# A change to a kernel

A Trainium2 kernel in raw Bass. Each change is traced through the code before it is run; then its result is given, and at the end why.

## The inputs

From the reference program:

~~~python
D_MODEL = 1024
BATCH = 1
SEQ = 512
DEPTH = 1
MIX_WIDTH = D_MODEL
DA_HEADS = 4
DA_QK_DIM = 64
DA_V_DIM = 2 * DA_QK_DIM
DA_WIDTH = DA_HEADS * DA_V_DIM
RET_HEADS = 4
RET_QK_DIM = 64
RET_V_DIM = 2 * RET_QK_DIM
RET_WIDTH = RET_HEADS * RET_V_DIM
Q_BLOCK = 128
RET_CHUNK = 128
EPS = 1e-6
DA_Q_COLS = DA_HEADS * 2 * DA_QK_DIM
DA_K_COLS = DA_HEADS * 2 * DA_QK_DIM
DA_V_COLS = DA_WIDTH
DA_G_COLS = DA_WIDTH
RET_Q_COLS = RET_HEADS * RET_QK_DIM
RET_K_COLS = RET_HEADS * RET_QK_DIM
RET_V_COLS = RET_WIDTH
RET_G_COLS = RET_WIDTH
IN_WIDTH = DA_Q_COLS + DA_K_COLS + DA_V_COLS + DA_G_COLS + RET_Q_COLS + RET_K_COLS + RET_V_COLS + RET_G_COLS
DEPTH_2 = 2
N_MIXERS = 2
N_MLSTM_LAYERS = (DEPTH_2 + N_MIXERS - 1) // N_MIXERS
N_ATTN_LAYERS = DEPTH_2 // N_MIXERS
MLSTM_HEADS = 4
MLSTM_QK_DIM = D_MODEL // (2 * MLSTM_HEADS)
MLSTM_V_DIM = D_MODEL // MLSTM_HEADS
MLSTM_CHUNK = 128
MLSTM_N_GATES = 4 * MLSTM_HEADS
FGATE_BIAS_LO = 3.0
FGATE_BIAS_HI = 6.0
def setup_inputs(seed=0):
    out = dict(first_inputs(seed))
    for name, value in second_inputs(seed + 1).items():
        if name != "x":
            out[name + "_2"] = value
    return out
def setup_inputs(seed=0):
    import zlib
    import numpy as np
    out = dict(_drawn_inputs(seed))
    spreads = {}
    factors = {'q_norm_w': 5.575,
     'k_norm_w': 6.895,
     'lambda_q1': 27.403,
     'lambda_k2': 3.135,
     'subln_w': 5.984,
     'norm_ffn_w_2': 3.168,
     'norm_final_w_2': 8.049,
     'mlstm_norm_w_2': 5.407,
     'attn_sink_2': 64.0,
     'attn_w_in_2': 3.0,
     'attn_w_out_2': 2.986}
    for name, (base, spread) in spreads.items():
        noise = np.random.default_rng([zlib.crc32(name.encode()), seed]).standard_normal(out[name].shape)
        drawn = base * np.exp(spread * noise) if base else spread * noise
        out[name] = __import__('jax').numpy.asarray(drawn.astype(out[name].dtype))
    for name, factor in factors.items():
        out[name] = (out[name] * factor).astype(out[name].dtype)
    return out
~~~

## The kernel

This version passes the check below. Parts that the changes do not touch are left out, as marked.

~~~python
from collections import deque
import concourse.bass as bass
from concourse import mybir
ALU = mybir.AluOpType
ACT = mybir.ActivationFunctionType
F32 = mybir.dt.float32
F32R = mybir.dt.float32r
I32 = mybir.dt.int32
AX_X = mybir.AxisListType.X
S = 512
D = 1024
KT = 8
EPS = 1e-6
NEG = -1e30
LAMBDA_INIT = 0.8 - 0.6 * 1.0
SLOPES = [2.0 ** (-8.0 * (i + 1) / 4) for i in range(4)]
NFR = 25
NFT = 12
NSC = 1400
FH = 11
MAGIC = 12582912.0
C_N1, C_MIX0, C_MIX1, C_FFN0, C_FFN1, C_FIN, C_MLN = 0, 8, 16, 24, 32, 40, 48
C_QN, C_KN, C_SUB, C_BG = 56, 57, 58, 59
C_LAM, C_DEC, C_SINK, NSMALL = 60, 316, 324, 340
K_ID, K_TF, K_TB, K_BAND, K_PERM, K_GS, K_FREQ, K_SGN, NCONST = (
# ... lines 26 to 36 left out
WHEN = {}
def due(toks):
    if isinstance(toks, tuple) and len(toks) == 2 and isinstance(toks[0], str):
        toks = [toks]
# ... lines 41 to 46 left out
class Queue:
    def __init__(self, name):
        self.name, self.items, self.n, self.seen, self.t = name, [], 0, {}, 0.0
    def add(self, fn, after, inc, us=0.1):
        self.t = max(self.t, due(after)) + us
        need = {}
        for k, v in flat(after):
            if self.seen.get(k, 0) < v:
                self.seen[k] = v
                need[k] = v
        self.items.append((list(need.items()), fn, inc))
    def op(self, fn, *after, us=0.1):
        self.n += 1
        self.add(fn, after, (self.name, 1), us)
        WHEN[self.name, self.n] = self.t + 0.07
        return (self.name, self.n)
    def quiet(self, fn, *after, us=0.1):
        self.add(fn, after, None, us)
    def play(self, eng, sems):
        for need, fn, inc in self.items:
            for k, v in need:
                eng.wait_ge(sems[k], v)
            ins = fn(eng)
            if inc:
                ins.then_inc(sems[inc[0]], inc[1])
# ... lines 72 to 74 left out
    def take(self):
        assert self.q, "no free buffer"
        return self.q.popleft()
    def put(self, i, *toks):
        self.q.append((i, flat(toks)))
# ... lines 80 to 114 left out
def blocks_kernel(nc, A, out):
    WHEN.clear()
    soon = deque()
    PE, AC, DV, PO, SP = Queue("pe"), Queue("ac"), Queue("dv"), Queue("po"), Queue("sp")
    def sb(name, shape, dt=F32):
        return nc.alloc_sbuf_tensor(name, shape, dt)
    XT = sb("XT", [128, KT, S])
    XH = sb("XH", [128, KT, S], F32R)
    XL = sb("XL", [128, KT, S], F32R)
    RB = sb("RB", [128, S])
    ACC = sb("ACC", [128, S])
    RAW = sb("RAW", [128, 2, 2048])
    WH = sb("WH", [128, 2, 2048], F32R)
    WL = sb("WL", [128, 2, 2048], F32R)
    CO = sb("CO", [128, NCONST])
    SM = sb("SM", [128, NSMALL])
    G = sb("G", [128, KT, S])
    at, _ = nc.bump_sbuf(4 * 4 * 258 * 4)
    VV = nc.alloc_sbuf_tensor_at("VV", [128, 4 * 4 * 258], F32R, offset=at)
    VF = nc.alloc_sbuf_tensor_at("VF", [128, 4 * 4 * 258], F32, offset=at)
    at, _ = nc.bump_sbuf(NFR * S * 4)
    FR = nc.alloc_sbuf_tensor_at("FR", [128, NFR, S], F32R, offset=at)
    FP = nc.alloc_sbuf_tensor_at("FP", [128, NFR, S], F32, offset=at)
    FT = sb("FT", [128, NFT, S])
    STR = sb("STR", [128, 896])
    ONE = sb("ONE", [128, 128])
    MH = sb("MH", [128, 32])
    SC = sb("SC", [128, NSC])
    PS = nc.alloc_psum_tensor("PS", [128, 8, 512], F32)
    sems = {k: nc.alloc_semaphore("s_" + k) for k in ("pe", "ac", "dv", "po", "sp")}
    def dsem(name):
        sems[name] = nc.alloc_semaphore("d_" + name)
        return name
    bank, fr, ft = Free(8), Free(NFR), Free(NFT)
    cols = [0]
    def sc(n=1):
        at = cols[0]
        cols[0] += n
        assert cols[0] <= NSC
        return SC[:, at:at + n]
    def act(o, i, f, *after, scale=1.0, bias=None, accum=None):
        us = 0.1 + 0.00083 * width(o) + (0 if accum is None else 0.19)
        if bias is None:
            return AC.op(lambda e: e.activation(o, i, f, scale=scale) if accum is None else
                         e.activation(o, i, f, scale=scale, accum_out=accum), *after, us=us)
        return AC.op(lambda e: e.activation(o, i, f, scale=scale, bias=bias) if accum is None else
                     e.activation(o, i, f, scale=scale, bias=bias, accum_out=accum), *after, us=us)
    def copy(o, i, *after, scale=1.0):
        return act(o, i, ACT.Copy, *after, scale=scale)
    def dve_us(o):
        return 0.07 + 0.00104 * width(o)
    def tt(o, a, b, op, *after, q=DV):
        us = dve_us(o) if q is DV else 0.3 + 0.165 * width(o)
        return q.op(lambda e: e.tensor_tensor(o, a, b, op), *after, us=us)
    def ts(o, a, s1, op0, *after, s2=None, op1=None, q=DV):
        if op1 is None:
            return q.op(lambda e: e.tensor_scalar(o, a, s1, None, op0), *after, us=dve_us(o))
        return q.op(lambda e: e.tensor_scalar(o, a, s1, s2, op0, op1), *after, us=dve_us(o))
    def stt(o, a, s, b, op0, op1, *after):
        return DV.op(lambda e: e.scalar_tensor_tensor(out=o, in0=a, scalar=s, in1=b, op0=op0, op1=op1), *after,
                     us=dve_us(o))
    def mm(o, l, r, start, stop, *after, last=None):
        f = lambda e: e.matmul(o, l, r, start=start, stop=stop, skip_group_check=True)
        us = 0.00042 * width(o)
        if stop if last is None else last:
            return PE.op(f, *after, us=us)
        PE.quiet(f, *after, us=us)
        return None
    def mm3(o, L, R, start, stop, *after, last=None):
        mm(o, L[0], R[0], start, False, *after, last=False)
        mm(o, L[0], R[1], False, False, last=False)
        return mm(o, L[1], R[0], False, stop, last=last)
    def mm4(o, l, r, start, stop, *after, last=None, us=None):
        f = lambda e: e.matmul(o, l, r, start=start, stop=stop, skip_group_check=True)
        us = 4 * 0.00042 * width(o) if us is None else us
        if stop if last is None else last:
            return PE.op(f, *after, us=us)
        PE.quiet(f, *after, us=us)
        return None
    def tr(o, i, ident, *after, last=True):
        f = lambda e: e.transpose(o, i, ident)
        if last:
            return PE.op(f, *after, us=0.11)
        PE.quiet(f, *after, us=0.11)
        return None
    def split(src, h, l, *after):
        th = copy(h, src, *after)
        tl = tt(l, src, h.bitcast(F32), ALU.subtract, *after, th)
        return [th, tl]
    IDN = CO[:, K_ID:K_ID + 128]
    def load(dst, src, name, *after):
        s = dsem(name)
        SP.add(lambda e: e.dma_start(dst, src), after, (s, 16), 0.1)
# ... lines 208 to 215 stand in the diff
        chunks.append((A["w_in"][{"g": 0, "a": 4, "q": 6, "r": 10, "v": 12}[c[0]] + int(c[1])], 8, 256))
    for c in range(4):
        chunks.append((A["w_out"][c], 8, 256))
    chunks.append((A["m_gate"][0], 8, 128))
    M_ORDER = ("q0", "v0", "q1", "v1", "g0", "q2", "v2", "g1", "q3", "v3", "g2", "g3")
    for c in M_ORDER:
        chunks.append((A["m_in"][3 * int(c[1]) + "gvq".index(c[0])], 8, 256))
    for c in range(4):
        chunks.append((A["m_out"][c], 8, 256))
    def ffn_chunks(l):
        for half in range(2):
            for j in range(FH):
                chunks.append((A["f_in"][l * 22 + half * FH + j], 8, 256))
            for dp in range(4):
                n = (l * 2 + half) * 4 + dp
# ... lines 231 to 237 stand in the diff
    ffn_chunks(1)
# ... lines 239 to 274 stand in the diff
            w_at[0] += 1
    w_next = [0]
    def w_use(ahead=True):
        j = w_next[0]
        w_next[0] += 1
        for i in (j, j + 1) if ahead else (j,):
            if i < len(chunks) and w_split[i] is None:
                w_prep(i)
# ... lines 283 to 294 stand in the diff
    xs = [None] * KT
    st = {"x": [t_x[d // 2] for d in range(KT)], "xfree": None, "acc_read": None, "rb_read": None, "acc": None}
    def prep_tile(d, wcol):
        prep_square(d)
        if wcol != C_FIN:
            prep_parts(d, wcol)
    def prep_square(d):
        x = XT[:, d, :]
        if d == 0:
            st["acc"] = act(ACC[:, :], x, ACT.Square, st["x"][d], st["acc_read"])
        else:
            b, fb = ft.take()
            t = act(FT[:, b, :], x, ACT.Square, st["x"][d], fb)
            st["acc"] = tt(ACC[:, :], ACC[:, :], FT[:, b, :], ALU.add, t, st["acc"])
            ft.put(b, st["acc"])
# ... lines 310 to 317 stand in the diff
    def norm_col():
        b, fb = bank.take()
        for i in range(4):
            t = mm(PS[:, b, i:i + 1], ACC[:, i * 128:(i + 1) * 128], ONE[:, 0:1], True, True,
                   st["acc"], fb, t_one, last=(i == 3))
        st["acc_read"] = t
        m, rc = sc(4), sc(4)
        t = ts(m, PS[:, b, 0:4], 1.0 / D, ALU.mult, t, s2=EPS, op1=ALU.add)
        bank.put(b, t)
        st["rc"], st["rct"] = rc, rpow(rc, m, 4, t)
    def spread(b, col, tok, fb):
        for i in range(4):
            t = tr(PS[:, b, i * 128:(i + 1) * 128], col(i), IDN, tok, fb, t_co, last=(i == 3))
        return t
    def norm_bcast():
        b, fb = bank.take()
        rc = st["rc"]
        t = spread(b, lambda i: rc[:, i:i + 1].to_broadcast([128, 128]), st["rct"], fb)
        st["rbt"] = copy(RB[:, :], PS[:, b, :], t, st["rb_read"])
        bank.put(b, st["rbt"])
    def proj_fm(h, l, wt, c0, b, fb):
        for k in range(KT):
            yield [wt[k], xs[k], fb]
            t = mm3(PS[:, b, :], (h[:, k, c0:c0 + 128], l[:, k, c0:c0 + 128]), (XH[:, k, :], XL[:, k, :]),
                    k == 0, k == KT - 1, wt[k], xs[k], fb)
        st["pt"] = t
    def proj_tm(h, l, wt, i, b, fb):
        for k in range(KT):
            if k % 2 == 0:
                yield [wt[k], xs[k], fb]
            t = mm3(PS[:, b, 0:256], (XH[:, k, i * 128:(i + 1) * 128], XL[:, k, i * 128:(i + 1) * 128]),
                    (h[:, k, 0:256], l[:, k, 0:256]), k == 0, k == KT - 1, wt[k], xs[k], fb)
# ... lines 350 to 352 left out
        later.append([n, fn])
    def tick():
        for x in later:
            x[0] -= 1
        for x in [x for x in later if x[0] <= 0]:
            later.remove(x)
            x[1]()
    def drain():
        while later:
            tick()
    def fm_tile(h, l, wt, c0):
        b, fb = bank.take()
        yield from proj_fm(h, l, wt, c0, b, fb)
# ... lines 366 to 377 stand in the diff
    def gate_tile(b, t, g, func):
        t1 = tt(G[:, g, :], PS[:, b, :], RB[:, :], ALU.mult, t, st["rbt"], st.get(("g", g)))
        bank.put(b, t1)
        st["rb_read"] = t1
        ready["g", g] = act(G[:, g, :], G[:, g, :], func, t1)
    VT = VF[:, 0:4096].rearrange("p (a i n) -> p a i n", a=2, i=4)
    def block1_proj():
        for c in B_ORDER:
            n = int(c[1])
            if c[0] == "a":
                yield from vproj("va", n)
                if n == 1:
                    small1()
# ... lines 391 to 393 left out
            elif c[0] == "q":
                while len(fr.q) < 4 + 2 * held[0]:
                    yield None
                j, h, l, wt = w_use()
                for u in range(2):
                    yield from fm_tile(h, l, wt, u * 128)
# ... lines 400 to 404 left out
            elif c[0] == "g":
                j, h, l, wt = w_use()
                for u in range(2):
                    yield from fm_tile(h, l, wt, u * 128)
                    gate_tile(st["pb"], st["pt"], 2 * n + u, ACT.Silu)
                w_done[j] = st["pt"]
            else:
                while len(fr.q) < 4 + 2 * held[0]:
                    yield None
                j, h, l, wt = w_use()
                for u in range(2):
                    fh, f1 = fr.take()
                    fl, f2 = fr.take()
                    yield from fm_tile(h, l, wt, u * 128)
                    b, t = st["pb"], st["pt"]
                    f, ff = ft.take()
                    t1 = stt(FT[:, f, :], PS[:, b, :], 1.0 if n == 0 else 0.125, RB[:, :], ALU.mult, ALU.mult, t, st["rbt"], ff)
                    bank.put(b, t1)
                    st["rb_read"] = t1
                    tk = split(FT[:, f, :], FR[:, fh, :], FR[:, fl, :], t1, f1, f2)
                    ft.put(f, tk)
                    ready["rqk", n, u] = (fh, fl, tk)
# ... lines 427 to 429 left out
        st["xfree"] = st["pt"]
    def qk_step2(hd, u, got):
        w8, tw8 = ready["w8"]
        x = qk_norm2(got, (w8[:, hd:hd + 1], tw8) if u == 0 else (SM[:, C_KN:C_KN + 1], t_sm))
# ... lines 434 to 439 left out
    def vproj(name, c):
        toks = []
        j, h, l, wt = w_use()
        if name == "va" and c == 0:
            bs = [bank.take() for _ in range(4)]
            for k in range(KT):
                yield [wt[k], xs[k]]
                for i, (b, fb) in enumerate(bs):
                    t = mm3(PS[:, b, 0:256], (XH[:, k, i * 128:(i + 1) * 128], XL[:, k, i * 128:(i + 1) * 128]),
                            (h[:, k, 0:256], l[:, k, 0:256]), k == 0, k == KT - 1, wt[k], xs[k], fb)
            norm_col()
            for i, (b, fb) in enumerate(bs):
                toks.append(v_out(b, t, VT[:, 0, i, 0:256], i))
# ... lines 453 to 463 left out
        t1 = copy(o, PS[:, b, 0:256], t, st["rct"], scale=st["rc"][:, i:i + 1])
# ... lines 465 to 467 left out
    def qk_norm1(b, t):
        f, ff = ft.take()
        q, qf = ft.take()
        t1 = copy(FT[:, f, :], PS[:, b, :], t, ff)
        t2 = act(FT[:, q, :], PS[:, b, :], ACT.Square, t, qf)
        bank.put(b, t1, t2)
        return f, t1, q, t2
    def qk_norm2(got, w):
        f, t1, q, t2 = got
        b, fb = bank.take()
# ... lines 478 to 483 left out
        rc = st["rc"].unsqueeze(2).to_broadcast([128, 4, 2])
# ... lines 485 to 493 left out
    def qk_norm3(x):
        f, t1, n, t, w = x
        b, fb = bank.take()
# ... lines 497 to 502 left out
        tk = split(FT[:, f, :], FR[:, fh, :], FR[:, fl, :], t, f1, f2)
        ft.put(f, tk)
        return fh, fl, tk
    def small1():
# ... lines 507 to 510 left out
        ta = tt(p1, a(0), a(1), ALU.mult, t0)
        tb = tt(p2, a(2), a(3), ALU.mult, t0)
        ta = DV.op(lambda e: e.reduce_sum(l1, p1, AX_X), ta)
        tb = DV.op(lambda e: e.reduce_sum(l2, p2, AX_X), tb)
        ta = act(e1, l1, ACT.Exp, ta)
# ... lines 516 to 537 left out
    def log_sigmoid(o, x, tmp, *after):
# ... lines 539 to 545 left out
        t2 = ts(v, u, -1.0, ALU.add, t)
        yield [tl, t2]
        t2 = tt(nx, y, v, ALU.subtract, t2, tl)
        t2 = tt(y, nx, w, ALU.add, t2, tl)
        yield [t2]
        t3 = ts(ax, x, 0.0, ALU.min, t2, *after)
# ... lines 552 to 557 left out
    def diff_heads():
        w0, wf = fr.take_run(4)
# ... lines 560 to 617 left out
        s1, s2 = {}, {}
# ... lines 619 to 650 left out
        q, qf = ft.take()
        t2 = act(FT[:, q, :], PS[:, b, :], ACT.Square, t, qf)
# ... lines 653 to 659 left out
        q, t2, t1, g = x
        b, fb = bank.take()
# ... lines 662 to 669 left out
        p, t, t1, g, _ = x
        b, fb = bank.take()
# ... lines 672 to 675 left out
    def ret_heads():
# ... lines 677 to 684 left out
        last, strip = [st["bias_read"], ef], {}
# ... lines 686 to 693 left out
        for n in range(len(items) + 3):
# ... lines 695 to 718 left out
            if k >= 0:
# ... lines 720 to 727 left out
                x, tk = got.pop(k)
# ... lines 729 to 751 left out
    def out_proj(next_w):
        mt = {}
        def parts(k):
            (a, fa), (b, fb) = fr.take(), fr.take()
            tk = split(G[:, k, :], FR[:, a, :], FR[:, b, :], ready["mix", k], fa, fb)
# ... lines 757 to 765 left out
        def piece(c, cur, k, u):
            j, h, l, wt, bs, todo = cur
            b, fb = bs[u]
            ma, mb, tk = mt[k]
# ... lines 770 to 781 left out
        while two[0][5] or two[1][5]:
# ... lines 783 to 791 left out
            while len(mt) < KT and ("mix", len(mt)) in ready and due(ready["mix", len(mt)]) <= PE.t:
# ... lines 793 to 795 left out
            if not two[c][5]:
                w_done[two[c][0]] = t
                if c == 0:
                    w_prep(two[0][0] + 2)
                adds()
        assert w_split[two[0][0] + 2] is not None
        for c in (2, 3):
            x = w_use()
            cur = [*x, [bank.take(), bank.take()], None]
            for u in range(2):
                for k in range(KT):
# ... lines 807 to 810 left out
        for a, b, tk in mt.values():
            fr.put(a, t)
            fr.put(b, t)
        for k in range(KT):
            ready.pop(("mix", k))
            ready.pop(("mixl", k), None)
    def add_tile(d, b, t, next_w):
        x = XT[:, d, :]
        tx = tt(x, x, PS[:, b, :], ALU.add, t, st["x"][d], xs[d])
        bank.put(b, tx)
        st["x"][d] = tx
        if next_w is not None:
            prep_tile(d, next_w)
    def ffn(l, next_w, at_mid=None):
        first = True
        for half in range(2):
            hid = []
            hf = [(fr.take(), fr.take()) for _ in range(FH)]
            for f in range(FH):
                j, h, lo, wt = w_use()
                bg, fg = bank.take()
                for _ in proj_fm(h, lo, wt, 0, bg, fg):
                    pass
                tg = st["pt"]
                if first:
                    norm_col()
                bu, fu = bank.take()
                for _ in proj_fm(h, lo, wt, 128, bu, fu):
# ... lines 839 to 846 left out
                u, fu_ = ft.take()
                t1 = tt(FT[:, a, :], PS[:, bg, :], RB[:, :], ALU.mult, tg, st["rbt"], fa)
                t2 = act(FT[:, s, :], FT[:, a, :], ACT.Silu, t1, fs)
                t3 = tt(FT[:, u, :], PS[:, bu, :], RB[:, :], ALU.mult, tu, st["rbt"], fu_)
                st["rb_read"] = t3
                bank.put(bg, t1)
                bank.put(bu, t3)
                t4 = tt(FT[:, a, :], FT[:, s, :], FT[:, u, :], ALU.mult, t2, t3)
                ft.put(s, t4)
                ft.put(u, t4)
                (hh, f1), (hl, f2) = hf[f]
                tk = split(FT[:, a, :], FR[:, hh, :], FR[:, hl, :], t4, f1, f2)
                ft.put(a, tk)
# ... lines 860 to 866 stand in the diff
                    j, h, lo, wt = w_use()
                    for u, (b, fb) in enumerate((b0, b1)):
                        for k in range(nk):
                            hh, hl, tk = hid[k0 + k]
                            t = mm3(PS[:, b, :], (h[:, k, u * 128:u * 128 + 128], lo[:, k, u * 128:u * 128 + 128]),
                                    (FR[:, hh, :], FR[:, hl, :]), k0 + k == 0, k0 + k == FH - 1, wt[k], tk, fb,
                                    last=(k == nk - 1))
                        if nk == 5:
                            add_tile(2 * dp + u, b, t, next_w if half == 1 else None)
                    w_done[j] = t
# ... lines 877 to 885 stand in the diff
        b, tp = ready.pop("mgate")
        T = [ft.take() for _ in range(8)]
        F = [FT[:, x[0], :] for x in T]
        fr_ = [x[1] for x in T]
        t = tt(F[0], PS[:, b, :], RB[:, :], ALU.mult, tp, st["rbt"], fr_)
        st["rb_read"] = t
        bank.put(b, t)
        t = ts(F[0], F[0], SM[:, C_BG:C_BG + 1], ALU.add, t, t_sm)
        yield [t]
        tl = yield from log_sigmoid(F[7], F[0], F[1:7], t, fr_)
        yield [tl]
        ones = ONE[64:96, 0:1].to_broadcast([32, S])
        ones2 = ONE[96:128, 0:1].to_broadcast([32, S])
        B, Aa, M, NM, m = F[1], F[2], F[3], F[4], F[5]
        ta = DV.op(lambda e: e.tensor_tensor_scan(B[0:32, :], ones, F[7][64:96, :], 0.0, ALU.mult, ALU.add), tl, t_one, us=0.6)
        yield [ta]
        tb = DV.op(lambda e: e.tensor_tensor_scan(B[32:64, ::-1], ones2, F[7][96:128, ::-1], 0.0, ALU.mult, ALU.add), tl, t_one, us=0.6)
        yield [tb]
        t = tt(Aa[0:64, :], F[0][0:64, :], B[0:64, :], ALU.subtract, ta, tb)
        ta = DV.op(lambda e: e.tensor_tensor_scan(M[0:32, :], Aa[0:32, :], Aa[0:32, :], 0.0, ALU.max, ALU.max), t, us=0.6)
        yield [ta]
        tb = DV.op(lambda e: e.tensor_tensor_scan(M[32:64, ::-1], Aa[32:64, ::-1], Aa[32:64, ::-1], 0.0, ALU.max, ALU.max), t, us=0.6)
        yield [tb]
        t1 = ts(NM[0:64, :], M[0:64, :], -1.0, ALU.mult, ta, tb)
        t2 = tt(m[0:64, :], B[0:64, :], M[0:64, :], ALU.add, ta, tb)
        t2 = act(m[0:64, :], m[0:64, :], ACT.Exp, t2, scale=-1.0)
        acol, ecol = sc(256), sc(256)
        yield [t1, t2]
        ncol = sc(256)
        b2, f2 = bank.take()
        for i in range(4):
            c = slice(i * 128, i * 128 + 128)
            t3 = tr(PS[:, b2, i * 64:i * 64 + 64], NM[0:64, c], CO[0:64, K_ID:K_ID + 64], t1, f2, t_co, last=(i == 3))
        tc = DV.op(lambda e: e.tensor_copy(ncol, PS[:, b2, 0:256]), t3)
        bank.put(b2, tc)
        b1, f1 = bank.take()
        for i in range(4):
            c = slice(i * 128, i * 128 + 128)
            tr(PS[:, b1, i * 64:i * 64 + 64], Aa[0:64, c], CO[0:64, K_ID:K_ID + 64], t, f1, t_co, last=False)
        for i in range(4):
            c = slice(i * 128, i * 128 + 128)
            t3 = tr(PS[:, b1, 256 + i * 64:256 + i * 64 + 64], m[0:64, c], CO[0:64, K_ID:K_ID + 64], t2, last=(i == 3))
        ta = DV.op(lambda e: e.tensor_copy(acol, PS[:, b1, 0:256]), t3)
        tb = DV.op(lambda e: e.tensor_copy(ecol, PS[:, b1, 256:512]), t3)
        bank.put(b1, ta, tb)
        for i in range(8):
            ft.put(T[i][0], t, t1, t3, tl, ta)
        ready["mg"] = (acol, ecol, [ta, tb], ncol, tc)
    def m_proj():
        j, h, l, wt = w_use()
        yield from fm_tile(h, l, wt, 0)
        bg, tg = st["pb"], st["pt"]
        w_done[j] = tg
        norm_col()
        vv_free = st["vv_free"]
        V = VF[:, :].rearrange("p (s i n) -> p s i n", s=4, i=4)
        tv = DV.op(lambda e: e.memset(V[:, :, :, 256:258], 1.0), vv_free)
        for c in M_ORDER:
            hd = int(c[1])
            if c[0] == "g":
                j, h, l, wt = w_use()
                for u in range(2):
                    yield from fm_tile(h, l, wt, u * 128)
# ... lines 949 to 951 left out
                    ready["g", g] = ts(G[:, g, :], G[:, g, :], SM[:, C_MLN + g:C_MLN + g + 1], ALU.mult, ready["g", g], t_sm)
                w_done[j] = t
                continue
            if c[0] == "v":
                j, h, l, wt = w_use()
                toks = [tv]
                for i in range(4):
                    b, fb = bank.take()
                    yield from proj_tm(h, l, wt, i, b, fb)
# ... lines 961 to 970 left out
            j, h, l, wt = w_use()
            got = [(fr.take(), fr.take()) for _ in range(2)]
            for u in range(2):
# ... lines 974 to 979 left out
                if u == 1:
                    t1 = copy(FR[:, fh, :], PS[:, b, :], t, f1)
                    t2 = tt(FR[:, fl, :], PS[:, b, :], FR[:, fh, :].bitcast(F32), ALU.subtract, t1, t, f2)
                    bank.put(b, t1, t2)
                    tk = [t1, t2]
                else:
                    f, ff = ft.take()
# ... lines 987 to 989 left out
                    tk = split(FT[:, f, :], FR[:, fh, :], FR[:, fl, :], t1, f1, f2)
# ... lines 991 to 994 left out
    def m_heads():
# ... lines 996 to 999 left out
        def rows(hd):
            nmb = []
            for d in range(2):
# ... lines 1003 to 1005 left out
                f, ff = ft.take()
# ... lines 1007 to 1010 left out
        def part(hd, kt):
# ... lines 1012 to 1017 left out
            rd = []
# ... lines 1019 to 1046 left out
        def outp(hd, i):
# ... lines 1048 to 1050 left out
            for d in range(2):
                b, fb = bank.take()
                ks = range(0, i + 1) if d == 0 else range(i, 4)
                for kt in ks:
                    gb, tk = x["gtok"][d, kt]
                    t = mm4(PS[:, b, 0:258], FP[:, gb, c], V[:, hd, kt, :], kt == ks[0], kt == ks[-1], tk, ready["mv", hd], fb)
                dn, rn, ng = sc(), sc(), sc()
# ... lines 1058 to 1062 left out
            f, ff = ft.take()
            (b0, r0, t0), (b1, r1, t1) = res
            ta = ts(FT[:, f, 0:256], PS[:, b0, 0:256], r0, ALU.mult, t0, ff)
# ... lines 1066 to 1069 left out
            t2 = act(FT[:, f, 256:512], FT[:, f, 0:256], ACT.Square, tb, ff, accum=ss)
            t2 = ts(me, ss, 1.0 / 256, ALU.mult, t2, s2=EPS, op1=ALU.add)
            t2 = rpow(pw, me, 1, t2)
# ... lines 1073 to 1082 left out
        for hd in range(4):
# ... lines 1084 to 1098 left out
            for i in range(4):
                g = H[hd]["gtok"]
                yield [g[d, kt][1] for d in range(2) for kt in (range(0, i + 1) if d == 0 else range(i, 4))]
                n1 = outp(hd, i)
# ... lines 1103 to 1109 left out
    def m_turn(hd, i, f, tok):
# ... lines 1111 to 1113 left out
        b, fb = bank.take()
        for u in range(2):
            t = tr(PS[:, b, u * 128:(u + 1) * 128], FT[:, f, u * 128:(u + 1) * 128], IDN, tok, fb, t_co, last=(u == 1))
        ft.put(f, t)
        g0 = 2 * hd
        o = G[:, g0:g0 + 2, i * 128:(i + 1) * 128]
        t = tt(o, PS[:, b, 0:256].rearrange("p (u n) -> p u n", u=2), o, ALU.mult, t, ready["g", g0], ready["g", g0 + 1])
# ... lines 1121 to 1125 left out
    def a_rope_tables():
        T = [ft.take() for _ in range(4)]
        ci, cs = ft.take()
        si, ss = ft.take()
        F = [FT[:, x[0], :] for x in T]
        free = [x[1] for x in T] + [cs, ss]
        pi = F[3].bitcast(I32)
        s = dsem("pos")
        SP.add(lambda e: e.dma_start(pi, A["pos"]), [free], (s, 16))
        t = DV.op(lambda e: e.tensor_copy(F[0], pi), (s, 16), free)
        t = ts(F[0], F[0], CO[:, K_FREQ:K_FREQ + 1], ALU.mult, t, t_co)
        t = ts(F[1], F[0], 0.15915494309189535, ALU.mult, t, s2=MAGIC, op1=ALU.add)
        t = ts(F[1], F[1], -MAGIC, ALU.add, t)
        c1, c2 = 6.28125, 0.0019350051879882812
        c3 = 6.283185307179586 - c1 - c2
        t = stt(F[0], F[1], -c1, F[0], ALU.mult, ALU.add, t)
        t = stt(F[0], F[1], -c2, F[0], ALU.mult, ALU.add, t)
        t = stt(F[0], F[1], -c3, F[0], ALU.mult, ALU.add, t)
        t = ts(F[0], F[0], 3.1415925, ALU.min, t, s2=-3.1415925, op1=ALU.max)
        ta = act(FT[:, si, :], F[0], ACT.Sin, t)
        tb = act(F[2], F[0], ACT.Sin, t, scale=0.5)
        ta = ts(FT[:, si, :], FT[:, si, :], CO[:, K_SGN:K_SGN + 1], ALU.mult, ta, t_co)
        tb = tt(F[1], F[2], F[2], ALU.mult, tb)
        tb = ts(FT[:, ci, :], F[1], -2.0, ALU.mult, tb, s2=1.0, op1=ALU.add)
        for x in T:
            ft.put(x[0], ta, tb)
        ready["rope"] = (ci, si, [ta, tb])
    def rope(b, t, scale):
        f, ff = ft.take()
        g, gf = ft.take()
        if "rope_r" not in ready:
            ci, si, tr_ = ready["rope"]
            ready["rope_r"] = st["rb_read"] = [
                tt(FT[:, x, :], FT[:, x, :], RB[:, :], ALU.mult, tr_, st["rbt"]) for x in (ci, si)]
        t1 = copy(FT[:, f, :], PS[:, b, :], t, ff, scale=scale)
        bank.put(b, t1)
        return f, g, gf, t1
    def rope2(x):
        f, g, gf, t1 = x
        ci, si, _ = ready["rope"]
        tr_ = ready["rope_r"]
        b, fb = bank.take()
        t2 = mm(PS[:, b, :], CO[:, K_PERM:K_PERM + 128], FT[:, f, :], True, True, t1, fb, t_co)
        ta = tt(FT[:, g, :], PS[:, b, :], FT[:, si, :], ALU.mult, t2, tr_, gf)
        bank.put(b, ta)
        tb = tt(FT[:, f, :], FT[:, f, :], FT[:, ci, :], ALU.mult, t2, tr_, t1)
        tb = tt(FT[:, f, :], FT[:, f, :], FT[:, g, :], ALU.add, ta, tb)
# ... lines 1173 to 1175 left out
        tk = split(FT[:, f, :], FR[:, fh, :], FR[:, fl, :], tb, f1, f2)
        ft.put(f, tk)
        st["rope_read"] = [ta, tb]
        return fh, fl, tk
    def a_proj():
        V = VF[:, 0:1024].rearrange("p (i n) -> p i n", i=4)
        nsk = sc(16)
        ready["nsk"] = (nsk, ts(nsk, SM[:, C_SINK:C_SINK + 16], -1.0, ALU.mult, t_sm))
        def finish(key, u, x):
            ready.setdefault(key + ("l",), []).append(rope2(x))
            held[0] -= 1
            if u == 1:
                ready[key] = ready[key + ("l",)]
# ... lines 1189 to 1195 stand in the diff
                for i in range(4):
                    b, fb = bank.take()
                    yield from proj_tm(h, l, wt, i, b, fb)
                    t = st["pt"]
                    r = st["rc"][:, i:i + 1]
                    t1 = copy(V[:, i, :], PS[:, b, 0:256], t, st["rct"], st["vv_free"], scale=r)
                    bank.put(b, t1)
                    toks.append(t1)
                    if i % 2:
                        tick()
                w_done[j] = t
                ready["av"] = toks
                continue
# ... lines 1209 to 1211 left out
            for u in range(2):
                yield from fm_tile(h, l, wt, u * 128)
                b, t = st["pb"], st["pt"]
                if c == 0 and u == 0:
                    norm_col()
# ... lines 1217 to 1224 left out
        st["xfree"] = t
# ... lines 1226 to 1228 left out
    def a_heads():
        V = VF[:, 0:1024].rearrange("p (i n) -> p i n", i=4)
        p0, pf = fr.take_run(8)
        pfree = [pf, pf]
        nsk, tns = ready["nsk"]
        items = [(pr, qb, ab) for pr in range(4) for qb in range(4) for ab in range(2)]
        def stage1(n):
            pr, qb, ab = items[n]
            m = pr // 2
            k0, k1 = max(qb - 1, 0), min(qb + 2, 4)
            W = (k1 - k0) * 128
            mo = K_BAND + (128 if qb == 0 else 0)
            mask = CO[:, mo:mo + W]
# ... lines 1242 to 1248 stand in the diff
                b, fb = bank.take()
                qq = slice(qb * 128, qb * 128 + 128)
# ... lines 1251 to 1273 stand in the diff
            toks = []
            for g in range(2):
                b, fb = bank.take()
                for k in range(W // 128):
                    t = tr(PS[:, b, k * 128:(k + 1) * 128], FT[:, S_[g], k * 128:(k + 1) * 128], IDN, tw[g], fb, t_co,
                           last=(k == W // 128 - 1))
                ft.put(S_[g], t)
                tk = copy(FP[:, x0 + g, 0:W], PS[:, b, 0:W], t, pfree[n // 2 % 2])
                toks.append(tk)
                bank.put(b, tk)
            return toks, W
        hold = {}
        def stage4(n, ptok, W):
# ... lines 1287 to 1292 left out
            nk = W // 128
            for k in range(nk):
                kc = slice(k * 128, k * 128 + 128)
                for u in range(2):
                    x = p0 + 4 * (n // 2 % 2) + 2 * u
                    t = mm4(PS[64 * u:64 * u + 64, b, 0:256], V[:, k0 + k, (2 * m + u) * 64:(2 * m + u) * 64 + 64],
                            FP[:, x:x + 2, kc], k == 0, k == nk - 1, ptok, hold[0], ready["av"], fb,
                            last=(u == 1 and k == nk - 1), us=0.22)
            pfree[n // 2 % 2] = t
            o = G[:, 2 * pr:2 * pr + 2, qb * 128:(qb + 1) * 128]
            t1 = copy(o, PS[:, b, 0:256].rearrange("p (g n) -> p g n", g=2), t, st["g", 2 * pr], st["g", 2 * pr + 1])
# ... lines 1304 to 1313 left out
        s1, s2, s3 = {}, {}, {}
        for n in range(len(items) + 3):
# ... lines 1316 to 1320 left out
            if n - 1 in s1:
                s2[n - 1] = stage2(*s1.pop(n - 1))
            if n - 3 in s3:
                yield s3[n - 3][0]
                stage4(n - 3, *s3.pop(n - 3))
            if n - 2 in s2:
                yield s2[n - 2][2]
                s3[n - 2] = stage3(n - 2, *s2.pop(n - 2))
        for i in range(8):
            fr.put(p0 + i, st["apv"])
        for x in ready["ak",]:
            fr.put(x[0], st["apv"])
            fr.put(x[1], st["apv"])
# ... lines 1334 to 1339 stand in the diff
            yield None
        st["fr_kept"] = 8
        yield from diff_heads()
        yield from ret_heads()
    def chain(*gens):
        for g in gens:
            yield from g
    weave(chain(block1_proj(), out_proj(C_MIX0)), side1(), PE, bank, soon)
    for g in range(8):
        ready.pop(("g", g))
    cols[0] = 0
    weave(chain(m_proj(), out_proj(C_FFN0)), m_heads(), PE, bank, soon)
    cols[0] = 0
    ffn(0, C_MIX1, a_rope_tables)
# ... lines 1354 to 1375 stand in the diff
        @block.vector
        def _(e):
            DV.play(e, sems)
        @block.gpsimd
        def _(e):
            PO.play(e, sems)
        @block.tensor
        def _(e):
            PE.play(e, sems)
def lay_out(inputs):
    import numpy as np
    f = np.float32
    a = {k: np.asarray(v) for k, v in inputs.items()}
# ... lines 1389 to 1415 left out
    for l in range(2):
        for half in range(2):
            w = fo[l][half * 1408:(half + 1) * 1408]
            oa.append(pack(w[:768], list(range(8))))
            ob.append(pack(w[768:], list(range(8))))
# ... lines 1421 to 1424 left out
    small = np.concatenate([
# ... lines 1426 to 1430 left out
    assert small.shape == (128, NSMALL)
# ... lines 1432 to 1434 left out
    tf = np.where(q >= p, 0.0, NEG)
    tb = np.where(q <= p, 0.0, NEG)
    band = np.concatenate([np.where(q >= p, 0.0, -NEG), np.zeros((128, 128)), np.where(q <= p, 0.0, -NEG)], axis=1)
# ... lines 1438 to 1480 left out
~~~

## The check

Each version is built for the chip and then run in the instruction-level simulator with its race detector on. The run must end, and the outputs must be finite and agree with the reference within bounds. A version can fail by a data race, a semaphore race, a deadlock, NaN or inf, wrong values, a read of memory that it has not written, or a refusal by the build. The simulator fills memory that was never written with NaN and refuses most reads of bytes that still belong to an earlier tile.

## Change 1, to the kernel above

~~~diff
--- before.py
+++ after.py
@@ -208,8 +208,6 @@
         WHEN[s, 16] = SP.t + 3.0
         return (s, 16)
     xv = A["xT"].rearrange("(k p) s -> p k s", p=128)
-    t_sm = load(SM[:, :], A["small"], "sm")
-    t_x = [load(XT[:, 2 * i:2 * i + 2, :], xv[:, 2 * i:2 * i + 2, :], f"x{i}") for i in range(1)]
     chunks = []
     B_ORDER = ("a0", "a1", "q0", "g0", "q1", "g1", "q2", "v0", "q3", "v1", "r0", "r1", "g2", "g3")
     for c in B_ORDER:
@@ -231,7 +229,8 @@
                 chunks.append((A["f_oa"][n], 6, 256))
                 chunks.append((A["f_ob"][n], 5, 256))
     ffn_chunks(0)
-    for c in range(6):
+    A_ORDER = (0, 2, 1, 3, 4, 5)
+    for c in A_ORDER:
         chunks.append((A["a_in"][c], 8, 256))
     for c in range(4):
         chunks.append((A["a_out"][c], 8, 256))
@@ -239,36 +238,28 @@
     wd = [dsem("w0"), dsem("w1")]
     w_split = [None] * len(chunks)
     w_done = [None] * len(chunks)
-    w_at, w_part = [0], {}
+    w_at = [0]
     def w_load(j):
         ap, nk, wdt = chunks[j]
         dst = RAW[:, j % 2, 0:nk * wdt]
         after = w_split[j - 2][-1] if j >= 2 else None
-        if j == 0:
-            half = nk * wdt // 2
-            SP.add(lambda e: e.dma_start(dst[:, 0:half], ap[:, 0:half]), [], (wd[0], 16), 1.5)
-            WHEN[wd[0], 16] = SP.t + 2.0
-            return
-        tok = (wd[j % 2], 16 * (j // 2 + 1))
+        tok = (wd[j % 2], 16 * ((j + 1) // 2))
         SP.add(lambda e: e.dma_start(dst, ap), [after], (wd[j % 2], 16), 3.0)
         WHEN[tok] = SP.t + 2.0
-    def w_prep(j, halves=(0, 1)):
+    def w_prep(j):
         while w_at[0] < min(j + 2, len(chunks)):
             if w_at[0] >= 2 and w_split[w_at[0] - 2] is None:
                 break
             w_load(w_at[0])
             w_at[0] += 1
         ap, nk, wdt = chunks[j]
-        toks = w_part.pop(j, [])
+        toks = []
         n0 = (nk + 1) // 2
         free = w_done[j - 2] if j >= 2 else None
-        for a, b in [((0, n0), (n0, nk))[i] for i in halves]:
+        for a, b in ((0, n0), (n0, nk)):
             r = RAW[:, j % 2, a * wdt:b * wdt]
-            here = w0b if j == 0 and a else (wd[j % 2], 16 * (j // 2 + 1))
-            toks.append(split(r, WH[:, j % 2, a * wdt:b * wdt], WL[:, j % 2, a * wdt:b * wdt], here, free))
-        if 1 not in halves:
-            w_part[j] = toks
-            return
+            toks.append(split(r, WH[:, j % 2, a * wdt:b * wdt], WL[:, j % 2, a * wdt:b * wdt],
+                              (wd[j % 2], 16 * ((j + 1) // 2)), free))
         w_split[j] = toks
         if w_at[0] == j + 2 and w_at[0] < len(chunks):
             w_load(w_at[0])
@@ -283,12 +274,15 @@
         ap, nk, wdt = chunks[j]
         h = WH[:, j % 2, 0:nk * wdt].rearrange("p (k n) -> p k n", n=wdt)
         l = WL[:, j % 2, 0:nk * wdt].rearrange("p (k n) -> p k n", n=wdt)
-        n0 = (nk + 1) // 2
-        return j, h, l, [w_split[j][0 if k < n0 else 1] for k in range(nk)]
-    w_load(0)
-    t_x += [load(XT[:, 2 * i:2 * i + 2, :], xv[:, 2 * i:2 * i + 2, :], f"x{i}") for i in range(1, 2)]
-    w0b = load(RAW[:, 0, 1024:2048], chunks[0][0][:, 1024:2048], "w0b")
-    t_x += [load(XT[:, 2 * i:2 * i + 2, :], xv[:, 2 * i:2 * i + 2, :], f"x{i}") for i in range(2, 4)]
+        return j, h, l, [w_split[j][k * len(w_split[j]) // nk] for k in range(nk)]
+    t_x, t_w0, t_n1 = [], [], None
+    for i in range(4):
+        part = slice(512 * i, 512 * i + 512)
+        t_x.append(load(XT[:, 2 * i:2 * i + 2, :], xv[:, 2 * i:2 * i + 2, :], f"x{i}"))
+        t_w0.append(load(RAW[:, 0, part], chunks[0][0][:, part], f"w0{i}"))
+        if i == 0:
+            t_n1 = load(SM[:, 0:8], A["small"][:, 0:8], "n1")
+    t_sm = load(SM[:, 8:NSMALL], A["small"][:, 8:NSMALL], "sm")
     w_load(1)
     w_at[0] = 2
     t_co = load(CO[:, :], A["const"], "co")
@@ -310,8 +304,9 @@
     def prep_parts(d, wcol):
         w = SM[:, wcol + d:wcol + d + 1]
         x = XT[:, d, :]
-        h = copy(XH[:, d, :], x, st["x"][d], t_sm, st["xfree"], scale=w)
-        l = stt(XL[:, d, :], x, w, XH[:, d, :].bitcast(F32), ALU.mult, ALU.subtract, h, st["x"][d], t_sm, st["xfree"])
+        tw = t_n1 if wcol == C_N1 else t_sm
+        h = copy(XH[:, d, :], x, st["x"][d], tw, st["xfree"], scale=w)
+        l = stt(XL[:, d, :], x, w, XH[:, d, :].bitcast(F32), ALU.mult, ALU.subtract, h, st["x"][d], tw, st["xfree"])
         xs[d] = [h, l]
     def rpow(o, i, n, *after):
         return tt(o, i, MH[:, 0:n], ALU.pow, *after, t_mh, q=PO)
@@ -366,12 +361,18 @@
         st["pb"] = b
     t_one = DV.op(lambda e: e.memset(ONE[:, :], 1.0))
     t_mh = PO.op(lambda e: e.memset(MH[:, :], -0.5))
+    def warm_up():
+        b, fb = bank.take()
+        for i in range(16):
+            t = mm(PS[:, b, 0:128], ONE[:, :], ONE[:, :], True, True, t_one, fb, last=(i == 15))
+        bank.put(b, t)
     def prep_all(wcol):
-        w_prep(0, (0,))
-        for d in range(KT):
-            prep_parts(d, wcol)
-            if d == 2:
-                w_prep(0, (1,))
+        w_split[0] = []
+        for i in range(4):
+            part = slice(512 * i, 512 * i + 512)
+            w_split[0].append(split(RAW[:, 0, part], WH[:, 0, part], WL[:, 0, part], t_w0[i]))
+            prep_parts(2 * i, wcol)
+            prep_parts(2 * i + 1, wcol)
         for d in range(KT):
             prep_square(d)
     ready = {}
@@ -860,7 +861,7 @@
                 hid.append((hh, hl, tk))
             if half == 1:
                 st["xfree"] = tu
-            for dp in range(4):
+            for dp in range(3 if half == 1 and next_w == C_FIN else 4):
                 b0, b1 = bank.take(), bank.take()
                 k0 = 0
                 for nk in (6, 5):
@@ -877,9 +878,65 @@
                     k0 += nk
                 if half == 1 and dp == 1 and at_mid is not None:
                     at_mid()
+            if half == 1 and next_w == C_FIN:
+                last_pair(hid)
+                return
             for hh, hl, tk in hid:
                 fr.put(hh, t)
                 fr.put(hl, t)
+    def last_pair(hid):
+        YT, oo = G, out.rearrange("(k p) s -> p k s", p=128)
+        cw = lambda d: SM[:, C_FIN + d:C_FIN + d + 1]
+        tm = [copy(YT[:, d, :], XT[:, d, :], st["x"][d], t_sm, st["g", d], scale=cw(d)) for d in range(6)]
+        ws = [w_use(), w_use()]
+        bs = [bank.take(), bank.take()]
+        bn = [bank.take() for _ in range(2)]
+        sq = [ft.take() for _ in range(2)]
+        so = dsem("out")
+        half = [slice(0, 256), slice(256, 512)]
+        quarter = [slice(128 * i, 128 * i + 128) for i in range(4)]
+        sqt, mul = {}, {}
+        def tile(th, u, ks):
+            c, (b, fb) = half[th], bs[u]
+            for k in ks:
+                j, h, lo, wt = ws[k // 6]
+                hh, hl, tk = hid[k]
+                t = mm3(PS[:, b, c], (h[:, k % 6, u * 128:u * 128 + 128], lo[:, k % 6, u * 128:u * 128 + 128]),
+                        (FR[:, hh, c], FR[:, hl, c]), k == 0, k == FH - 1, wt[k % 6], tk, fb, last=(k == ks[-1]))
+            if k == FH - 1:
+                x = XT[:, 6 + u, c]
+                t = tt(x, x, PS[:, b, c], ALU.add, t, st["x"][6 + u], xs[6 + u])
+                q, qf = sq[u]
+                sqt[th, u] = act(FT[:, q, c], x, ACT.Square, t, qf)
+                mul[th, u] = copy(YT[:, 6 + u, c], x, t, t_sm, st["g", 6 + u], scale=cw(6 + u))
+        def sums(th):
+            (b, fb), rc, m = bn[th], sc(2), sc(2)
+            for i in range(2):
+                mm(PS[:, b, i:i + 1], ACC[:, quarter[2 * th + i]], ONE[:, 0:1], i == 0, False, st["acc"], fb, t_one, last=False)
+            for u in range(2):
+                for i in range(2):
+                    t = mm(PS[:, b, i:i + 1], FT[:, sq[u][0], quarter[2 * th + i]], ONE[:, 0:1], False, u == 1, sqt[th, u],
+                           last=(u == 1 and i == 1))
+            t = ts(m, PS[:, b, 0:2], 1.0 / D, ALU.mult, t, s2=EPS, op1=ALU.add)
+            return rc, rpow(rc, m, 2, t)
+        def store(th, rc, t):
+            b, c = bn[th][0], half[th]
+            for i in range(2):
+                t2 = tr(PS[:, b, 128 + 128 * i:256 + 128 * i], rc[:, i:i + 1].to_broadcast([128, 128]), IDN, t, t_co, last=(i == 1))
+            for lo, hi in ((0, 4), (4, 6), (6, 8)):
+                y = YT[:, lo:hi, c]
+                r = PS[:, b, 128:384].unsqueeze(1).to_broadcast([128, hi - lo, 256])
+                t3 = tt(y, y, r, ALU.mult, t2, tm, [mul[th, 0], mul[th, 1]] if hi == 8 else None)
+                SP.add(lambda e, y=y, lo=lo, hi=hi: e.dma_start(oo[:, lo:hi, c], y), [t3], (so, 16))
+        every = list(range(FH))
+        tile(0, 0, every)
+        tile(0, 1, every)
+        tile(1, 0, every)
+        n0 = sums(0)
+        tile(1, 1, every[:6])
+        store(0, *n0)
+        tile(1, 1, every[6:])
+        store(1, *sums(1))
     def m_gates():
         while "mgate" not in ready:
             yield None
@@ -1189,7 +1246,7 @@
         def roped(key, u, x):
             held[0] += 1
             soon.append((x[3], lambda: finish(key, u, x)))
-        for c in range(6):
+        for c in A_ORDER:
             j, h, l, wt = w_use()
             if c == 1:
                 toks = []
@@ -1242,7 +1299,7 @@
             kh, kl, tk_ = ready["ak",][m]
             p = slice(64 * ab, 64 * ab + 64)
             hq = (2 * m + ab) * 4 + (pr % 2) * 2
-            mx, nm, es, sm, dn, rd = [sc(2) for _ in range(6)]
+            nm, sm, rd = [sc(2) for _ in range(3)]
             S_, t1 = [], []
             for g in range(2):
                 qh, ql, tq = ready["aq", pr][g]
@@ -1251,23 +1308,22 @@
                 t = mm3(PS[:, b, 0:W], (FR[p, qh, qq], FR[p, ql, qq]),
                         (FR[p, kh, k0 * 128:k1 * 128], FR[p, kl, k0 * 128:k1 * 128]), True, True, tq, tk_, fb)
                 s, sf = ft.take()
-                o_, i_, a_ = FT[:, s, 0:W], PS[:, b, 0:W], mx[:, g:g + 1]
-                x = DV.op(lambda e, o_=o_, i_=i_, a_=a_: e.tensor_tensor_reduce(
-                    out=o_, in0=i_, in1=mask, scale=1.0, scalar=-NEG, op0=ALU.add, op1=ALU.min, accum_out=a_), t, sf, t_co, us=0.45)
+                sink = nsk[:, hq + g:hq + g + 1]
+                y = PO.op(lambda e, o_=FT[:, s, W:W + 1], i_=sink: e.tensor_copy(o_, i_), tns, sf, us=0.3)
+                o_, i_, a_ = FT[:, s, 0:W], PS[:, b, 0:W], nm[:, g:g + 1]
+                x = DV.op(lambda e, o_=o_, i_=i_, a_=a_, sink=sink: e.tensor_tensor_reduce(
+                    out=o_, in0=i_, in1=mask, scale=1.0, scalar=sink, op0=ALU.add, op1=ALU.min, accum_out=a_),
+                    t, sf, t_co, tns, us=0.45)
                 bank.put(b, x)
                 S_.append(s)
-                t1.append(x)
-            t2 = tt(nm, mx, nsk[:, hq:hq + 2], ALU.min, t1, tns)
-            ta = tt(es, nm, nsk[:, hq:hq + 2], ALU.subtract, t2, tns)
+                t1.append([x, y])
             if qb == 3 and ab == 1:
                 st["aq_last", pr] = t
-            return S_, W, nm, sm, es, dn, rd, t1, t2, ta
-        def stage2(S_, W, nm, sm, es, dn, rd, t1, t2, ta):
-            t3 = [act(FT[:, S_[g], 0:W], FT[:, S_[g], 0:W], ACT.Exp, t2, t1, scale=-1.0, bias=nm[:, g:g + 1],
+            return S_, W, nm, sm, rd, t1
+        def stage2(S_, W, nm, sm, rd, t1):
+            t3 = [act(FT[:, S_[g], 0:W + 1], FT[:, S_[g], 0:W + 1], ACT.Exp, t1[g], scale=-1.0, bias=nm[:, g:g + 1],
                       accum=sm[:, g:g + 1]) for g in range(2)]
-            t4 = act(es, es, ACT.Exp, ta)
-            t = tt(dn, sm, es, ALU.add, t3, t4)
-            t = DV.op(lambda e: e.reciprocal(rd, dn), t)
+            t = DV.op(lambda e: e.reciprocal(rd, sm), t3)
             return S_, W, [ts(FT[:, S_[g], 0:W], FT[:, S_[g], 0:W], rd[:, g:g + 1], ALU.mult, t, t3) for g in range(2)]
         def stage3(n, S_, W, tw):
             x0 = p0 + 4 * (n // 2 % 2) + 2 * (n % 2)
@@ -1334,6 +1390,7 @@
         ci, si, _ = ready["rope"]
         ft.put(ci, st["rope_read"])
         ft.put(si, st["rope_read"])
+    warm_up()
     prep_all(C_N1)
     def side1():
         while "lam" not in ready:
@@ -1354,22 +1411,12 @@
     cols[0] = 0
     weave(chain(a_proj(), out_proj(C_FFN1)), a_heads(), PE, bank, soon)
     ffn(1, C_FIN)
-    norm_col()
-    rc = st["rc"]
-    b, fb = bank.take()
-    t = spread(b, lambda i: rc[:, i:i + 1].to_broadcast([128, 128]), st["rct"], fb)
-    oo = out.rearrange("(k p) s -> p k s", p=128)
-    so = dsem("out")
-    for d in range(KT):
-        f, ff = ft.take()
-        t1 = stt(FT[:, f, :], XT[:, d, :], SM[:, C_FIN + d:C_FIN + d + 1], PS[:, b, :], ALU.mult, ALU.mult, t, st["x"][d], ff)
-        SP.add(lambda e, d=d, f=f: e.dma_start(oo[:, d, :], FT[:, f, :]), [t1], (so, 16))
     assert w_next[0] == len(chunks)
     with nc.Block() as block:
         @block.sync
         def _(e):
             SP.play(e, sems)
-            e.wait_ge(sems["out"], 16 * KT)
+            e.wait_ge(sems["out"], 16 * 6)
         @block.scalar
         def _(e):
             AC.play(e, sems)
~~~

### Trace

1. The hunks in order.
 - Loads: the early `t_sm` and `t_x` go. `A_ORDER` reorders the `a_in` chunks.
 - `w_load`/`w_prep`: chunk 0 leaves `wd[0]`, and token values become `16 * ((j + 1) // 2)`.
 - `w_use`: the wait index becomes `k * len(...) // nk`. Chunk 0 arrives in four quarters on new semaphores, and SM in two loads, `n1` and `sm`.
 - `prep_parts`: waits `t_n1` for `C_N1`.
 - `warm_up`: 16 matmuls into one bank. `prep_all` splits chunk 0 in quarters.
 - `ffn`: the last pair of output tiles goes to `last_pair`, with four banks, two FT slots, G as output buffer and semaphore `out`.
 - `a_proj`: loop order.
 - `a_heads`: the sink becomes the reduce's start value and an extra FT column W.
 - Tail: the old final norm goes; the wait becomes 16 * 6.

2. Do weight semaphore values match? `w_load(0)` is never called, and `w_load(1)` then `w_at[0] = 2` follow.
 - j=1 is the first increment of `w1`, token 16*(2//2)=16.
 - j=2 is the first of `w0`, 16*(3//2)=16.
 - j=3 gives 32, j=4 gives 32, j=5 gives 48.
 - The n-th increment is always 16n. Reloading a half waits `w_split[j - 2][-1]`, which follows the previous load's data, so one semaphore never has two loads in flight.

3. Is chunk 0 split before use, and is RAW half 0 safe? `load(RAW[:, 0, part], ...)` has names `w00` to `w03`, distinct from `w0` and `w1`. `prep_all` appends four splits, each after `t_w0[i]`. The first `w_use` finds `w_split[0]` a list and calls `w_prep(1)`, which issues `w_load(2)` after `w_split[0][-1]`. That token holds ACT and DVE counts of the fourth split, and the earlier three have lower counts on the same queues. The Trainium skill states that ScalarE and VectorE queues are strict FIFO, and a count at that value contains the earlier increments. `w_load(3)` follows `w_split[1][-1]`.

4. Does the wait index pick the right split? With length 4 and nk=8, k//2 is right because a quarter is 512 = two k of 256. With length 2: nk=8 switches at k=4, nk=6 at k=3, nk=5 at k=3 (6//5=1), all equal to `n0`. Closed.

5. SM columns 0:8 come from `n1`, 8:340 from `sm`. `C_N1` is 0, so `wcol + d` is 0..7 with `tw = t_n1`. Every other printed use starts at 8 or later and waits `t_sm`. Nothing reads unloaded bytes there.

6. `warm_up` reads ONE after `t_one`, writes 128 columns of one bank, and puts the bank back with the last matmul's token. Nothing reads the result; the next taker's `fb` carries the token.

7. `A_ORDER` is used both for the chunk list and for the loop, so chunk and c agree. `c == 0 and u == 0` still comes first, so `st["rc"]` exists when c=1 scales V. Heads wait for `ready` keys; the lines that build the q and k keys are left out.

8. Sink arithmetic. Old: nm = min(mx, nsk), denominator = sum exp(nm - o) + exp(nm - nsk). New: the reduce starts from `scalar=sink`, so nm is the same minimum. Column W holds nsk, and Exp with scale -1 and bias nm adds exp(nm - nsk) into `accum`. W is 256 or 384, so column W is inside 512.
 Is it ordered? The GpSimd copy waits `tns, sf`; Exp waits `t1[g] = [x, y]`, both writers. The slot returns with the PE transpose token, which follows DVE's `ts`, which follows Exp, so the next GpSimd write comes after. The copy is SBUF to SBUF, so GpSimd touches no PSUM. The pointer scalar is [128,1] in SBUF, fp32; one tensor input is PSUM and one SBUF. The Trainium skill allows a [P,1] scalar on VectorE, and PSUM's one-tensor-input rule is kept.

9. `last_pair` bookkeeping. The dp=3 chunks are N-2 and N-1. The first `w_use` preps N-1, whose slot was freed by `w_done[N-3]`, set at the end of dp=2. k=0..5 uses ws[0]; 6..10 uses ws[1] with k%6 = 0..4. `w_next` ends at N. Six output DMAs give 96 = 16*6, the full total, so no partial count can satisfy the wait.

10. Do the sums include all tiles? ACC holds d=0..5, since `add_tile` ran for three pairs with `prep_tile`. `sq` adds tiles 6 and 7. In `sums`, only i=0 has start; it clears the bank's written bits, so i=1 overwrites its own column. The next four matmuls accumulate. The bank `bn[th]` has no other open group, so no later first matmul clears them. The `ts` read waits the last matmul. The store's transposes wait the GpSimd power, which waits `ts`, so that bank is read before it is rewritten. rc is on partitions by token, and the transposed broadcast lands in columns 128:384 in the right order.

11. G as YT: `st["g", d]` is waited; its latest assignments lie in left-out lines. The path is also closed by `st["x"][d]`, since the additions follow FFN matmuls that depend on the finished mixer projection, which read G. Tiles 6 and 7 wait `mul[th, 0], mul[th, 1]` before the third multiply, and the DMA waits `t3`. The DMA of half 0 and ACT's write of half 1 touch disjoint columns.

12. Split banks: does PE write a bank while DVE reads it? `tile(0, 0)` fills bs[0] columns 0:256 and queues DVE's add. `tile(0, 1)` uses bs[1]. `tile(1, 0)` then writes bs[0] columns 256:512, waiting only `wt`, `tk` and `fb`, already seen. No semaphore orders it after DVE's read of columns 0:256. The bytes are disjoint, but the bank and quadrants are shared, which the Trainium skill says must not be accessed at the same time.
 Can they meet? Between them PE runs 33 matmuls of 256 columns for `tile(0, 1)`, about 3.5 us by the kernel's 0.00042 per column. The add needs about 0.34 us once its token arrives, and DVE's earlier work is already due by then. So they do not coincide in time, though nothing enforces it. First-matmul clearing changes bits, not data, so columns 0:256 keep their values.

13. The other bank reuse: `tile(1, 1)` writes bs[1] after `sums(0)`, where PE waits `sqt[0, 1]`, which follows DVE's add of tile (0,1). That one is ordered. `store(0)` works in bn[0], and its transposes do not clear bits in bs[1], where `tile(1, 1)` is half accumulated. Its second part, k=6..10, has start False and adds on.

14. Weighing. Semaphore counts, sink arithmetic, chunk 0 and sums all close. The one open place is step 12: disjoint bytes of one bank, unordered by semaphore, separated by about 3 us. A check by bytes or by actual collision lets it pass; a check by bank and order alone would report a race. The riskiest closed access is the new sink column, held by `t1.append([x, y])`. The forecast is a pass, with the bank sharing as the main doubt.

Verdict before the run: it passes the check (chance of passing: 62 in 100).

### Result

The version failed with a data race.

~~~text
PsumBankConflict: PSUM bank conflict (core 0): PE WRITE(PS) and the earlier DVE READ(PS) both use PSUM bank 0, partitions 0-31, and nothing orders them: the earlier instruction is DVE instruction #1429 and engine PE is only synchronized with DVE instructions through #1428.
Prior Instruction I-5069 : DVE TensorTensor wait:S[s_pe]>=611 out=[dt.float32@XT_set+3072:[[4096, 128], [1, 256]]] in=[dt.float32@XT_set+3072:[[4096, 128], [1, 256]], dt.float32@PS_set:[[4096, 128], [1, 256]]] op=AluOpType.add  update:S[s_dv]++1
Current Instruction I-12917 :  PE Matmult out=[dt.float32@PS_set+256:[[4096, 128], [1, 256]]] in=[dt.float32r@FR_51_set+256:[[12800, 128], [1, 256]], dt.float32r@WH_set+2048:[[4096, 128], [1, 128]]] start_tensor_calc=True stop_tensor_calc=False tile_size=(128, 128) tile_position=(0, 0) 
~~~

## Trying a fix

Step 12 names this fault. DVE #1429 is the add of `tile(0, 0)` (XT offset 3072 = 6 * 512, bank 0); I-12917, writing PS+256, opens `tile(1, 0)`. PE is synchronized only through #1428. `bs[u]` must carry the add's token, which covers both pair banks.

~~~diff
--- before.py
+++ after.py
@@ -907,4 +907,5 @@
                 x = XT[:, 6 + u, c]
                 t = tt(x, x, PS[:, b, c], ALU.add, t, st["x"][6 + u], xs[6 + u])
+                bs[u] = (b, t)
                 q, qf = sq[u]
                 sqt[th, u] = act(FT[:, q, c], x, ACT.Square, t, qf)
~~~

The first matmul of `tile(1, 0)` now waits for the first add, so PE is synchronized through #1429; `tile(1, 1)` waits likewise for its own. No deadlock arises: each add needs only PE work queued before `tile(1, u)`. Counts and space stay unchanged. The norm banks already chain through GpSimd's power. What remains is a second fault hidden behind the first, in the sums, the output stores or left-out lines. Chance of passing: 86 in 100.

The patched version passed the check.

The pass confirms that carrying the add's token in `bs[u]` supplies the missing order; the patched version was not run on a chip. This cures the fault and keeps the half tiles. It gives up freedom for `tile(1, 0)` to start before the first add ends. For `tile(1, 1)` the wait is redundant, since `sums(0)` already orders PE after that add. No other place needs mending on the printed lines.

## Why change 1 failed

The message applies the rule by bank and partitions, whatever the bytes; the Trainium skill's PSUM page likewise guards by bank × quadrant. Before the change, `add_tile` returned each bank with the add's token, and the next taker waited on it. On a chip harm is unclear: a collision needs simultaneous access, and the estimated gap of about 3.5 us is not enforced.

The trace in hindsight. Step 12 found the exact pair and wrote "No semaphore orders it after DVE's read", then set it aside by time: "So they do not coincide in time, though nothing enforces it." Step 14 left open whether the check goes by bytes, by actual collision or by order, and forecast a pass. That was the error. The stated check runs a race detector, where an access that nothing orders counts. An estimate from `us` figures is no ordering.

The printed code already decided it: `c, (b, fb) = half[th], bs[u]` reuses the bank, and every wait of `tile(1, 0)` predates the add. The patched version changes only that, by replacing the old token in `bs[u]`.

Step 13 holds: `sums(0)` makes PE wait on `sqt[0, 1]`, which follows the add of `tile(0, 1)`, so bs[1] was ordered.

To carry over. When a change splits a matmul output tile into column halves of one PSUM bank, check that semaphores, directly or through a chain of engines, order the first half's evacuation before PE writes the second half. The same holds for any two engines that access one bank in the same quadrant. Disjoint columns and a long gap in time do not supply that order.
